# A change to a kernel

A Trainium2 kernel in Tile for eight cores. Each change is traced through the code before it is run; then its result is given, and at the end why.

## The inputs

From the reference program:

~~~python
D_MODEL = 2048
BATCH = 1
SEQ = 256
DEPTH = 2
MIX = D_MODEL
HALF = MIX // 2
HEAD_DIM = 128
N_HEADS = HALF // HEAD_DIM
POOL_WINDOWS = (2, 4, 8, 16)
POOL_GROUPS = len(POOL_WINDOWS)
POOL_GW = HALF // POOL_GROUPS
MOBA_BLOCK = 256
MOBA_TOPK = 3
MOBA_Q_CHUNK = 64
DSA_TOPK_MAX = 256
DSA_IDX_HEADS = 8
DSA_IDX_DIM = 64
DSA_Q_CHUNK = 128
CONV_WIDTH = 31
N_EVEN = (DEPTH + 1) // 2
N_ODD = DEPTH // 2
EVEN_WIDTHS = (HALF, HALF, HALF, HALF, MIX)
EVEN_IN = 4 * HALF + MIX
ODD_WIDTHS = (HALF, HALF, HALF, DSA_IDX_HEADS * DSA_IDX_DIM, DSA_IDX_HEADS, DSA_IDX_DIM, HALF, HALF, MIX)
ODD_IN = 5 * HALF + DSA_IDX_HEADS * DSA_IDX_DIM + DSA_IDX_HEADS + DSA_IDX_DIM + MIX
EPS = 1e-6
NEG_INF = -1e30
kernel_name = 'hybrid_pool_moba_dsa_conformer_trunk'
_drawn_inputs = setup_float32
def setup_float32(seed: int = 0) -> dict:
    key = jax.random.key(0)
    ks = jax.random.split(key, 18)
    f32 = jnp.float32
    def nrm(k, shape, s):
        return jax.random.normal(k, shape, f32) * s
    return {
        'x': nrm(ks[0], (BATCH, SEQ, D_MODEL), 1.0),
        'c': nrm(ks[1], (BATCH, D_MODEL), 1.0),
        'norm_g': 1.0 + nrm(ks[2], (DEPTH, D_MODEL), 0.02),
        'ada_w': nrm(ks[3], (DEPTH, D_MODEL, 3 * D_MODEL), 0.5 * D_MODEL ** -0.5),
        'ada_b': nrm(ks[4], (DEPTH, 3 * D_MODEL), 0.02),
        'w_out': nrm(ks[5], (DEPTH, MIX, D_MODEL), MIX ** -0.5),
        'ev_w_in': nrm(ks[6], (N_EVEN, D_MODEL, EVEN_IN), D_MODEL ** -0.5),
        'pool_w': nrm(ks[7], (N_EVEN, POOL_GROUPS, POOL_GW, POOL_GW), POOL_GW ** -0.5),
        'pool_scale': 1.0 + nrm(ks[8], (N_EVEN, HALF), 0.1),
        'moba_qn': 1.0 + nrm(ks[9], (N_EVEN, HEAD_DIM), 0.02),
        'moba_kn': 1.0 + nrm(ks[10], (N_EVEN, HEAD_DIM), 0.02),
        'od_w_in': nrm(ks[11], (N_ODD, D_MODEL, ODD_IN), D_MODEL ** -0.5),
        'dsa_qn': 1.0 + nrm(ks[12], (N_ODD, HEAD_DIM), 0.02),
        'dsa_kn': 1.0 + nrm(ks[13], (N_ODD, HEAD_DIM), 0.02),
        'conv_w': nrm(ks[14], (N_ODD, CONV_WIDTH, HALF), CONV_WIDTH ** -0.5),
        'conv_b': nrm(ks[15], (N_ODD, HALF), 0.02),
        'conv_ln_g': 1.0 + nrm(ks[16], (N_ODD, HALF), 0.02),
        'conv_ln_b': nrm(ks[17], (N_ODD, HALF), 0.02),
    }
def setup_float32(seed=0):
    import zlib
    import numpy as np
    out = dict(_drawn_inputs(seed))
    spreads = {}
    factors = {'norm_g': 5.089,
     'ada_b': 2.986,
     'pool_scale': 3.602,
     'moba_qn': 8.0,
     'moba_kn': 8.0,
     'dsa_qn': 8.0,
     'dsa_kn': 8.0,
     'conv_b': 8.0,
     'conv_ln_g': 8.0,
     'conv_ln_b': 8.0}
    for name, (base, spread) in spreads.items():
        noise = np.random.default_rng([zlib.crc32(name.encode()), seed]).standard_normal(out[name].shape)
        drawn = base * np.exp(spread * noise) if base else spread * noise
        out[name] = __import__('jax').numpy.asarray(drawn.astype(out[name].dtype))
    for name, factor in factors.items():
        out[name] = (out[name] * factor).astype(out[name].dtype)
    return out
def setup_inputs():
    return {k: jnp.asarray(v).astype(jnp.bfloat16) for k, v in setup_float32(0).items()}
~~~

## The kernel

This version passes the check below. Parts that the changes do not touch are left out, as marked.

~~~python
import contextlib
import math
import numpy as np
import concourse.bass as bass
from concourse import mybir
RG = [list(range(8))]
F32 = mybir.dt.float32
F32R = mybir.dt.float32r
F16 = mybir.dt.float16
BF16 = mybir.dt.bfloat16
AF = mybir.ActivationFunctionType
ALU = mybir.AluOpType
AX = mybir.AxisListType
C8 = ("core_a", "core_b", "hbm")
NEG = -1e30
YS = 1.0 / 16.0
XS = 1.0 / 16.0
def input_shard_spec():
    return {
        "norm_g": (None, C8),
        "w_out": (None, None, C8),
        "pool_w": (None, ("core_a", "core_b"), None, "hbm"),
        "pool_scale": (None, C8),
        "conv_w": (None, None, C8),
        "conv_b": (None, C8),
        "conv_ln_g": (None, C8),
        "conv_ln_b": (None, C8),
    }
def _tables():
    pos = np.arange(256)
    return np.where(pos[:, None] >= pos[None, :], 0.0, NEG).astype(np.float32).reshape(8, 32, 256)
def kernel(tc, ins, outs):
# ... lines 33 to 43 left out
    delt = np.tile(np.eye(32, dtype=np.float32), (4, 1))
    esel_d = nc.inline_tensor(esel.reshape(8, 256), name="tb_esel")
    delt_d = nc.inline_tensor(delt, name="tb_delt")
    sp, aq, gq = nc.sync, nc.scalar, nc.gpsimd
    PE, ACT, DVE, SPE = mybir.EngineType.PE, mybir.EngineType.Activation, mybir.EngineType.DVE, mybir.EngineType.SP
    pid = sp.partition_id()
    pida = aq.partition_id()
    pidv = nc.vector.partition_id()
    act = aq.activation
    V = nc.vector
    G = nc.gpsimd
    mm = nc.tensor.matmul
    SYNC = mybir.DependencyInfo(mybir.DependencyClass.Sync, mybir.DependencyReason.DATA)
    with (
        tc.tile_pool(name="sb", bufs=1) as sb,
        tc.tile_pool(name="wk", bufs=2) as wk,
        tc.tile_pool(name="ps", bufs=1, space=bass.MemoryType.PSUM) as ps,
        tc.manual_schedule(engines={PE, SPE, ACT, DVE}),
    ):
        def T(shape, dt, name, **k):
            return sb.tile(shape, dt, name=name, **k)
        def P(name, shape=(128, 512), dt=F32, tag="z", bufs=7):
            return ps.tile(list(shape), dt, name=name, tag=tag, bufs=bufs)
        wlog = []
        def wdma(dst, src, after=None, depth=3):
            i = sp.dma_start(out=dst, in_=src)
            if len(wlog) >= depth:
                tc.add_manual_dep(i.ins, wlog[-depth].ins.name, SYNC, reason="pace")
            if after is not None:
                tc.add_manual_dep(i.ins, after.ins.name, SYNC, reason="hold")
            wlog.append(i)
        ident = T([128, 128], F32, "ident")
        G.memset(ident[:], 1.0)
        G.affine_select(out=ident[:], in_=ident[:], pattern=[[-1, 128]], compare_op=ALU.is_equal, fill=0.0, base=0, channel_multiplier=1)
# ... lines 78 to 85 left out
        for t in range(2):
            G.dma_start(out=rows[20 + 6 * t : 26 + 6 * t, :], in_=abv[:, bass.ds(pidg * 256 + t * 128, 128)])
        G.dma_start(out=rows[16:20, :], in_=ins["norm_g"][:, :].rearrange("l (t p) -> (l t) p", p=128))
        x_n = [T([128, 2048], BF16, f"x_n{t}", tag=f"n{t}") for t in range(2)]
        for t in range(2):
            wdma(x_n[t][:], ins["x"][0, t * 128 : t * 128 + 128, :])
        nc.scalar.add_instruction(
            mybir.InstLoadActFuncSet(name=nc.get_next_instruction_name(), act_func_set_id=6, engine=ACT, ins=[], outs=[])
        )
        hcs = T([128, 2], F32, "hcs")
        aq.dma_start(out=hcs[:], in_=hc_d[bass.ds(pida, 1)].rearrange("o p c -> p (o c)"))
        rows2 = T([128, 128], BF16, "rows2")
        V.memset(rows2[:], 0.0)
        for i, nm in enumerate(("pool_scale", "moba_qn", "moba_kn", "dsa_qn", "dsa_kn", "conv_b", "conv_ln_g", "conv_ln_b")):
            G.dma_start(out=rows2[32 + i : 33 + i, :], in_=ins[nm][:, :])
        G.dma_start(out=rows2[40:71, :], in_=ins["conv_w"][0])
        ada = {}
        def ada_load(l, s, after=None, halves=(0, 1)):
            if halves[0] == 0:
                ada[l, s] = sb.tile([128, 16, 256], BF16, name=f"ada{l}{s}", tag="ada", bufs=3)
            src = ins["ada_w"][l].rearrange("(k p) n -> p k n", p=128)[:, :, bass.ds(pid * 256 + s * 2048, 256)]
            for h in halves:
                wdma(ada[l, s][:, h * 8 : h * 8 + 8, :], src[:, h * 8 : h * 8 + 8, :], after)
        ev = ins["ev_w_in"][0].rearrange("(k p) n -> p k n", p=128)
        od = ins["od_w_in"][0].rearrange("(k p) n -> p k n", p=128)
        wqk = T([128, 2, 16, 128], BF16, "wqk", tag="s8c")
        wu = T([128, 16, 256], BF16, "wu")
        wv = T([128, 16, 128], BF16, "wv", tag="s4b")
        wg = T([128, 2, 16, 128], BF16, "wg", tag="s8e")
        def ld(dst, src, off, n, after=None, halves=(0, 1)):
            for h in halves:
                wdma(dst[:, h * 8 : h * 8 + 8, :], src[:, h * 8 : h * 8 + 8, bass.ds(pid * n + off, n)], after)
        ada_load(0, 1)
        ld(wqk[:, 0], ev, 1024, 128, halves=(0,))
        ld(wqk[:, 1], ev, 2048, 128, halves=(0,))
        bias_s = T([128, 2, 256], BF16, "bias_s")
        band_s = T([128, 2, 256], F16, "band_s")
        pw = T([128, 2, 128], BF16, "pw")
        caus_s = T([32, 256], F32, "caus_s")
        esel_s = T([8, 256], F32, "esel_s")
        delt_s = T([128, 32], F32, "delt_s")
        eps = T([128, 1], F32, "eps")
        V.memset(eps[:], 1e-6)
        lnxs = T([128, 1], F32, "lnxs")
        V.memset(lnxs[:], -math.log(XS))
        lnxm = T([128, 1], F32, "lnxm")
        V.memset(lnxm[:], math.log(XS))
        lnys = T([128, 1], F32, "lnys")
        V.memset(lnys[:], math.log(YS))
        one_c = T([128, 1], F32, "one_c")
        V.memset(one_c[:], 1.0)
        wsrc = T([128, 512], BF16, "wsrc")
# ... lines 138 to 146 left out
        nwarm = [0]
        def warm(n):
            nwarm[0] += 1
            w = P(f"warm{nwarm[0]}")
            for _ in range(n):
                mm(w[:], ident_b[:], wsrc[:], start=True, stop=True)
        def sigmoid_of(dst, xc, lnf=None):
            act(dst, xc, AF.Exp, scale=-1.0)
            act(dst, dst, AF.Ln, bias=one_c[0 : dst.shape[0], :])
            if lnf is None:
                act(dst, dst, AF.Exp, scale=-1.0)
            else:
                act(dst, dst, AF.Exp, scale=-1.0, bias=lnf[:])
        class Exchange:
            open_block = None
            def __init__(self, outs):
                self.close()
                self.stack = contextlib.ExitStack()
                self.cc = self.stack.enter_context(tc.collective(replica_groups=RG, shared_outs=outs, sems=len(outs)))
                self.n = 0
                Exchange.open_block = self
            @staticmethod
            def close():
                if Exchange.open_block is not None:
                    Exchange.open_block.stack.close()
                    Exchange.open_block = None
            def send(self, dst, src, pattern="R p f -> S p R f", how="repeat"):
                sem = self.cc.sems[self.n]
                self.n += 1
                inc = self.cc.remote_dma_broadcast_einops(dst, src, remote_sem=sem, **{how: pattern})
                self.cc.wait_inc(sem, inc, acquire=[dst])
        warm(6)
        cp0 = P("cp0", (128, 16), BF16)
        nc.tensor.transpose(cp0[:], crow[:], ident_b[0:16, 0:16])
# ... lines 181 to 206 left out
        def copy_x(g, eng):
            eng(xT[:, 4 * g : 4 * g + 4, :], xps[g][:])
        mod = T([128, 2, 3, 2], F32, "mod")
        def ada_mm(l, s):
            pm = P(f"pm{l}{s}", (128, 2, 2), tag="pm", bufs=1)
            for t in range(2):
                for k in range(16):
                    mm(pm[:, t, :], ada[l, s][:, k, t * 128 : t * 128 + 128], cah[:, k, :], start=k == 0, stop=k == 15)
            return pm
        def ada_fin(l, s, pm):
            V.tensor_reduce(mod[:, l, s, :], pm[:], AX.X, ALU.add)
            o = 20 + l * 3 + s
            V.tensor_tensor(mod[:, l, s, :], mod[:, l, s, :], vec[:, o : o + 7 : 6], ALU.add)
        def ada_vec(l, s):
            ada_fin(l, s, ada_mm(l, s))
        def mk_a(dst, l):
            V.tensor_scalar(dst, mod[:, l, 1, :], XS, XS, ALU.mult, ALU.add)
            return V.tensor_tensor(dst, dst, vec[:, 16 + 2 * l : 18 + 2 * l], ALU.mult)
        def bcast_row(dst_ps, col2):
            for t in range(2):
                dg = wk.tile([128, 128], F32, name="dg", tag="dg")
                V.tensor_scalar(dg[:], ident[:], col2[:, t : t + 1], None, ALU.mult)
                mm(dst_ps[:, t * 128 : t * 128 + 128], ones[:], dg[:], start=True, stop=True)
        def stats(row_ps, col, l):
            lnv = wk.tile([128, 256], F32, name=f"lnv{l}", tag="lnv", bufs=1)
# ... lines 232 to 242 left out
        class Z:
            def __init__(self, nm, w, x, st):
                self.nm, self.w, self.x, self.st = nm, w, x, st
                self.z = P("z" + nm)
            def part(self, ks, first=True, x=None):
                for k in ks:
                    mm(self.z[:, 0:256], self.w[:, k, :], (x or self.x)(k)[:, 0:256], start=first and k == ks[0], stop=False)
                return self
            def whole(self, ks, first=True, last=True):
                for k in ks:
                    mm(self.z[:, 0:258], self.w[:, k, :], self.x(k)[:, 0:258], start=first and k == ks[0], stop=last and k == ks[-1])
                return self
            def shift(self):
                for k in range(16):
                    mm(self.z[:, 256:258], self.w[:, k, :], self.x(k)[:, 256:258], start=False, stop=k == 15)
                return self
            def bias(self):
                self.bp = wk.tile([128, 1], F32, name="bp" + self.nm, tag="bp")
                V.tensor_reduce(self.bp[:], self.z[:, 256:258], AX.X, ALU.add)
                return self
            def unscaled(self, dst):
                V.scalar_tensor_tensor(dst, self.st[0][:], self.bias().bp[:], self.z[:, 0:256], ALU.mult, ALU.add)
            def scaled(self):
                self.bias()
                t = wk.tile([128, 256], F32, name="zt" + self.nm, tag="zt")
                V.tensor_tensor(t[:], self.z[:, 0:256], self.st[1][:], ALU.mult)
                return t
        class QK:
            def __init__(self, src, nm, st):
                self.src, self.nm, self.sd2 = src, nm, st[3]
                self.sq = wk.tile([128, 256], F32R, name="sq" + nm, tag="sq")
                act(self.sq[:], src, AF.Square)
            def ssum(self):
                self.p = P("ssp" + self.nm)
                mm(self.p[:, 0:256], ones_r[:], self.sq[:], start=True, stop=False)
                mm(self.p[:, 0:256], ones_r[0:1, :], self.sd2[:], start=False, stop=True)
            def root(self):
                self.r = wk.tile([128, 256], F32, name="r" + self.nm, tag="qr")
                act(self.r[:], self.p[:, 0:256], AF.Ln, scale=1.0 / 128)
                act(self.r[:], self.r[:], AF.Exp, scale=-0.5)
            def fin(self, dst, col):
                self.root()
                V.scalar_tensor_tensor(dst, self.src, col, self.r[:], ALU.mult, ALU.mult)
        class Gate:
            def __init__(self, z, nm):
                t = z.scaled()
                self.c = T([128, 256], F32, "gc" + nm, tag="gc" + nm[1])
                self.s = T([128, 256], F32, "sg" + nm, tag="sg" + nm[1])
                V.tensor_scalar(self.c[:], t[:], z.bp[:], -40.0, ALU.add, ALU.max)
            def sig(self):
                sigmoid_of(self.s[:], self.c[:], lnys)
                return self
            def end(self):
                V.tensor_tensor(self.s[:], self.s[:], self.c[:], ALU.mult)
                return self.s[:]
        ada_vec(0, 1)
        mpay = T([128, 2], F32, "mpay")
        mp = mk_a(mpay[:], 0)
        mg = T([128, 8, 2], F32, "mg")
        bg = T([128, 8, 4], F16, "bg")
        ex = Exchange([mg[:], bg[:]])
        ex.send(mg[:], mpay[:])
        copy_x(0, V.tensor_copy)
        copy_x(1, nc.scalar.copy)
        copy_x(2, V.tensor_copy)
        copy_x(3, nc.scalar.copy)
        warm(10)
        sp.dma_start(out=caus_s[:], in_=caus_d[bass.ds(pid, 1)].rearrange("o q s -> q (o s)"))
        sp.dma_start(out=esel_s[:], in_=esel_d[:, :])
        sp.dma_start(out=delt_s[:], in_=delt_d[:, :])
        ld(wqk[:, 0], ev, 1024, 128, halves=(1,), after=mp)
        ld(wqk[:, 1], ev, 2048, 128, halves=(1,))
        ada_load(0, 0)
        ld(wg[:, 0], ev, 4096, 128)
        ld(wg[:, 1], ev, 5120, 128)
        for h in range(2):
            wdma(wu[:, h * 8 : h * 8 + 8, :], ev[:, h * 8 : h * 8 + 8, bass.ds((pid // 2) * 256, 256)])
        ld(wv, ev, 3072, 128)
        sp.dma_start(out=pw[:], in_=ins["pool_w"][0, 0].rearrange("(k p) n -> p k n", p=128))
        hh = T([128, 16, 258], F16, "hh", tag="s8b")
        hl = T([128, 16, 256], F16, "hl", tag="s8d")
        def mk_h(ks):
            for k in ks:
                A = mg[:, k // 2, k % 2 : k % 2 + 1]
                hi_k = act(hh[:, k, 0:256], xT[:, k, :], AF.Copy, scale=A)
                V.scalar_tensor_tensor(hl[:, k, :], xT[:, k, :], A, hh[:, k, 0:256], ALU.mult, ALU.subtract)
                if k == 0:
                    h0 = hi_k
            return h0
        xoT = T([128, 2, 256], F32, "xoT", tag="xoT")
        G.tensor_copy(xoT[:], xT[:, bass.ds(pidg * 2, 2), :])
        zqk = [Z("q0", wqk[:, 0], lambda k: hh[:, k, :], None), Z("k0", wqk[:, 1], lambda k: hh[:, k, :], None)]
        def qk_part(ks):
            for k in ks:
                for z in zqk:
                    mm(z.z[:, 0:256], z.w[:, k, :], hh[:, k, 0:256], start=k == 0, stop=False)
                    mm(z.z[:, 0:256], z.w[:, k, :], hl[:, k, :], start=False, stop=False)
        X0, X0l = lambda k: hh[:, k, :], lambda k: hl[:, k, :]
        h0 = mk_h(range(16))
        D = T([128, 2, 256], F32, "D", tag="sl")
        di = G.iota(D[:], [[-128, 2], [1, 256]], base=0, channel_multiplier=-1, allow_small_or_imprecise_dtypes=True)
        tc.add_manual_dep(di.ins, h0.ins.name, SYNC, reason="later")
        G.tensor_scalar(bias_s[:], D[:], hcs[:, 0:1], None, ALU.mult)
        G.affine_select(out=bias_s[:], in_=bias_s[:], pattern=[[128, 2], [-1, 256]], compare_op=ALU.is_ge, fill=NEG, base=0, channel_multiplier=1)
        rw = T([128, 256], F32, "rw", tag="tD")
        ri = G.iota(rw[:], [[1, 256]], base=1, channel_multiplier=0, allow_small_or_imprecise_dtypes=True)
        tc.add_manual_dep(ri.ins, h0.ins.name, SYNC, reason="later")
        G.tensor_scalar(rw[:], rw[:], hcs[:, 1:2], None, ALU.min)
# ... lines 351 to 358 left out
        V.tensor_tensor(bpay[:, :, 1], mod[:, 0, 0, :], bpay[:, :, 0], ALU.subtract)
        ex.send(bg[:], bpay[:].rearrange("p a b -> p (a b)"))
        qk_part(range(12, 16))
        st0 = stats(rp[:, 0:256], ssq[:], 0)
# ... lines 363 to 366 left out
        for t in range(2):
            di = G.tensor_scalar(D[:, t, :], D[:, t, :], hcs[:, 1:2], None, ALU.is_lt)
            tc.add_manual_dep(di.ins, b0.ins.name, SYNC, reason="later")
            G.tensor_tensor(D[:, t, :], D[:, t, :], rw[:], ALU.mult)
        G.affine_select(out=D[:], in_=D[:], pattern=[[-128, 2], [1, 256]], compare_op=ALU.is_ge, fill=0.0, base=0, channel_multiplier=-1)
# ... lines 372 to 374 left out
        yg0 = [T([128, 8, 256], F16, f"yg0{j}", tag=f"n{j}") for j in range(2)]
        ey0 = Exchange([yg0[0][:], yg0[1][:]])
        vp2 = P("vp2", (128, 128), BF16)
        nc.tensor.transpose(vp2[:], rows2[:], ident_b[:])
# ... lines 379 to 386 left out
        wo = [T([128, 16, 256], BF16, "wo0"), None]
        def wo_load(l, halves=(0, 1), after=None):
            if l:
                wo[1] = T([128, 16, 256], BF16, "wo1", tag="s8e")
            src = ins["w_out"][l].rearrange("(k p) n -> p k n", p=128)
            for h in halves:
                wdma(wo[l][:, h * 8 : h * 8 + 8, :], src[:, h * 8 : h * 8 + 8, :], after)
        ada_load(0, 2)
        ada_load(1, 1)
        wo_load(0)
        class Att:
            def __init__(self, nm, qT, kT):
                self.nm, self.qT, self.kT = nm, qT, kT
                self.pT = T([128, 2, 256], F16, "pT" + nm, tag="pT")
                self.s, self.p = [], []
            def scores(self, last=True):
                for t in range(2):
                    n = 128 * (t + 1)
                    s = P(f"s{self.nm}{t}")
                    mm(s[:, 0:n], self.qT[:, t * 128 : t * 128 + 128], self.kT[:, 0:n], start=True, stop=False)
                    mm(s[:, 0:n], ident_b[:], bias_s[:, t, 0:n], start=False, stop=last)
                    self.s.append(s)
            def mask(self, m):
                for t in range(2):
                    n = 128 * (t + 1)
                    mm(self.s[t][:, 0:n], idn[:], m[:, t, 0:n], start=False, stop=True)
            def softmax(self):
                self.st = []
                for t in range(2):
                    n = 128 * (t + 1)
                    s = self.s[t]
                    st = wk.tile([128, 4], F32, name=f"st{self.nm}{t}", tag="st")
                    V.tensor_reduce(st[:, 0:1], s[:, 0:n], AX.X, ALU.max, negate=True)
                    p = wk.tile([128, 256], F16, name=f"p{self.nm}{t}", tag="p")
                    act(p[:, 0:n], s[:, 0:n], AF.Exp, bias=st[:, 0:1], accum_out=st[:, 1:2])
                    self.p.append(p)
                    self.st.append(st)
            def norm(self):
                for t in range(2):
                    n = 128 * (t + 1)
                    st, p = self.st[t], self.p[t]
                    V.reciprocal(st[:, 2:3], st[:, 1:2])
                    V.tensor_scalar(p[:, 0:n], p[:, 0:n], st[:, 2:3], None, ALU.mult)
            def transp(self, cpy=V.tensor_copy):
                for t in range(2):
                    pp = P(f"pp{self.nm}{t}", (128, 2, 128), F16)
                    for u in range(t + 1):
                        nc.tensor.transpose(pp[:, u, :], self.p[t][:, u * 128 : u * 128 + 128], ident_h[:])
                    cpy(self.pT[:, 0 : t + 1, t * 128 : t * 128 + 128], pp[:, 0 : t + 1, :])
            def out(self, v):
                o = P("o" + self.nm)
                for t in range(2):
                    for u in range(t + 1):
                        mm(o[:, t * 128 : t * 128 + 128], v[:, u, :], self.pT[:, u, t * 128 : t * 128 + 128], start=u == 0, stop=u == t)
                return o
# ... lines 442 to 449 left out
        def mk_diag(js):
            for j in js:
                V.tensor_scalar(diag[:, j, :], ident_b[:], vec2[:, 40 + j : 41 + j], None, ALU.mult)
# ... lines 453 to 455 left out
        zg01.whole(range(16))
        for i, d in enumerate((qT0, kT0)):
            nqk[i].ssum()
            nqk[i].fin(d[:], qs[:, i : i + 1])
        us = T([128, 2, 2, 256], F16, "us")
        def u_rows(t):
            zu = P(f"zu{t}")
            for k in range(16):
                mm(zu[:, 0:256], hh[:, k, t * 128 : t * 128 + 128], wu[:, k, :], start=k == 0, stop=k == 15)
            return zu
        def u_out(t, zu):
            act(us[:, 0, t, :], zu[:, 0:256], AF.Copy, scale=st0[2][:, t : t + 1])
            V.scalar_tensor_tensor(us[:, 1, t, :], zu[:, 0:256], st0[2][:, t : t + 1], us[:, 0, t, :], ALU.mult, ALU.subtract)
# ... lines 469 to 485 left out
        for t in range(2):
            if t == 1:
                dT = T([128, 2, 2, 256], F16, "dT", tag="dT")
                dp = P("dp")
                for c in range(2):
                    for i in range(2):
                        for u in range(2):
                            mm(dp[:, c * 256 : c * 256 + 256], us[:, i, u, c * 128 : c * 128 + 128], band_s[:, u, :], start=i + u == 0, stop=i + u == 2)
                nc.scalar.copy(dT[:, 0].rearrange("p a b -> p (a b)"), dp[:])
                V.tensor_tensor(dT[:, 1].rearrange("p a b -> p (a b)"), dp[:], dT[:, 0].rearrange("p a b -> p (a b)"), ALU.subtract)
            for k in range(16):
# ... lines 497 to 503 left out
        y00 = V.scalar_tensor_tensor(ypay0[0][:], yp[:, 0:256], vec2[:, 32:33], sg00, ALU.mult, ALU.mult)
        ey0.send(yg0[0][:], ypay0[0][:])
        bvp = P("bvp0")
        for k in range(16):
            mm(bvp[:, 0:2], wv[:, k, :], hh[:, k, 256:258], start=k == 0, stop=k == 15)
        bv0 = T([128, 1], F32, "bv0")
        V.tensor_reduce(bv0[:], bvp[:, 0:2], AX.X, ALU.add)
        o0 = a0.out(vs)
        y01 = V.scalar_tensor_tensor(ypay0[1][:], o0[:, 0:256], bv0[:], sg01, ALU.add, ALU.mult)
        ey0.send(yg0[1][:], ypay0[1][:])
        warm(2)
        ada_vec(0, 2)
        gate0 = T([128, 2], F32, "gate0")
        V.tensor_scalar(gate0[:], mod[:, 0, 2, :], 1.0 / YS, None, ALU.mult)
        warm(2)
        ada_vec(1, 1)
        A1 = T([128, 2], F32, "A1")
        mk_a(A1[:], 1)
        warm(1)
        mk_diag(range(16, 31))
        xos = [P("xo0"), P("xo1")]
        for f in range(2):
            for r in range(8):
                mm(xos[f][:, 0:256], wo[0][:, r, f * 128 : f * 128 + 128], yg0[0][:, r, :], start=r == 0, stop=False)
        wix = T([128, 2, 648], BF16, "wix")
        wz = T([128, 5, 16, 128], BF16, "wz", tag="s20")
        wzg = T([128, 2, 16, 128], BF16, "wzg", tag="s8d")
        wdma(wix[:, :, 0:584], od[:, bass.ds(pid * 2, 2), 3072:3656], after=y01)
        sp.dma_start(out=wix[:, :, 584:648], in_=od[:, bass.ds(pid * 2, 2), 3592:3656])
        ada_load(1, 0)
        x1 = T([128, 2, 256], F32, "x1")
        sq1 = T([128, 2, 256], F32R, "sq1", tag="sl")
        xhi = [T([128, 256], F16, f"xhi{f}") for f in range(2)]
        xlo = T([128, 2, 256], F16, "xlo")
        blo = T([128, 2, 2], F16, "blo")
        xgh2 = T([128, 2, 8, 258], F16, "xgh", tag="h01")
        xgh = [xgh2[:, f] for f in range(2)]
        bg1 = T([128, 8, 4], F16, "bg1")
        sqg = T([8, 256], F32, "sqg")
        qpr = T([128, 8, 192], F32, "qpr", tag="h23")
        bsg = T([128, 8, 6], F32, "bsg")
        kig = T([128, 8, 32], F32, "kig")
        mkg = T([32, 8, 256], BF16, "mkg", tag="s4")
        clg = T([8, 512], F32, "clg")
        ex1 = Exchange([xgh[0][:, :, 0:256], xgh[1][:, :, 0:256], sqg[:], qpr[:], bg1[:], bsg[:], kig[:], clg[:], mkg[:]])
        CT = [(0, 128), (128, 128), (256, 128), (384, 128), (520, 128), (512, 128)]
        pay = T([128, 8, 192], F32, "pay", tag="s8b")
        G.memset(pay[:, :, 160:192], 0.0)
        bsum = T([128, 6], F32, "bsum")
        G.memset(bsum[:], 0.0)
        zix = []
        def idx(f, lo):
            src = xlo[:, f, :] if lo else xhi[f][:]
            for j, (c, m) in enumerate(CT):
                mm(zix[j // 2][0:m, j % 2 * 256 : j % 2 * 256 + 256], wix[:, f, c : c + m], src, start=f + lo + j % 2 == 0, stop=f + lo == 2 and j % 2 == 1)
        for f in range(2):
            for r in range(8):
                mm(xos[f][:, 0:256], wo[0][:, 8 + r, f * 128 : f * 128 + 128], yg0[1][:, r, :], start=False, stop=r == 7)
            V.scalar_tensor_tensor(x1[:, f, :], xos[f][:, 0:256], gate0[:, f : f + 1], xoT[:, f, :], ALU.mult, ALU.add)
            xi = act(xhi[f][:], x1[:, f, :], AF.Copy, scale=A1[:, f : f + 1])
            ex1.send(xgh[f][:, :, 0:256], xhi[f][:])
            act(sq1[:, f, :], x1[:, f, :], AF.Square)
        zix += [P(f"zix{i}") for i in range(3)]
        sqp = P("sqp")
        for f in range(2):
            V.scalar_tensor_tensor(xlo[:, f, :], x1[:, f, :], A1[:, f : f + 1], xhi[f][:], ALU.mult, ALU.subtract)
        idx(0, 0)
        idx(0, 1)
        for f in range(2):
            mm(sqp[0:1, 0:256], ones_r[:, 0:1], sq1[:, f, :], start=f == 0, stop=f == 1)
        idx(1, 0)
        idx(1, 1)
        sqr = T([1, 256], F32, "sqr")
        sqi = nc.scalar.copy(sqr[:], sqp[0:1, 0:256])
        ex1.send(sqg[:], sqr[:], "R p f -> S (R p) f")
        nc.scalar.copy(pay[:, :, 0:64].rearrange("p s (j q) -> p j s q", j=2), zix[0][:].rearrange("p (j s q) -> p j s q", j=2, s=8))
        V.tensor_copy(pay[:, :, 64:128].rearrange("p s (j q) -> p j s q", j=2), zix[1][:].rearrange("p (j s q) -> p j s q", j=2, s=8))
        nc.scalar.copy(pay[:, :, 128:160], zix[2][:, 0:256].rearrange("p (s q) -> p s q", s=8))
        V.tensor_copy(pay[0:8, :, 160:192], zix[2][0:8, 256:512].rearrange("p (s q) -> p s q", s=8))
        ex1.send(qpr[:], pay[:], "R p S f -> S p R f", "rearrange")
        ada_vec(1, 0)
        V.tensor_copy(blo[:, :, 0], mod[:, 1, 0, :])
        xl = V.tensor_tensor(blo[:, :, 1], mod[:, 1, 0, :], blo[:, :, 0], ALU.subtract)
        ex1.send(bg1[:], blo[:].rearrange("p a b -> p (a b)"))
        x1n = T([128, 2, 256], F32, "x1n", tag="xoT")
        xnp = P("xnp", (128, 2, 256))
        for t in range(2):
            for f in range(2):
                nc.tensor.transpose(xnp[:, t, f * 128 : f * 128 + 128], x1[:, f, t * 128 : t * 128 + 128], ident[:])
        nc.scalar.copy(x1n[:], xnp[:])
        warm(4)
        bix = P("bix")
        for j, (c, m) in enumerate(CT):
            for f in range(2):
                mm(bix[0:m, 2 * j : 2 * j + 2], wix[:, f, c : c + m], blo[:, f, :], start=j + f == 0, stop=j + f == 6)
        V.tensor_reduce(bsum[:, 0:5], bix[:, 0:10].rearrange("p (j b) -> p j b", b=2), AX.X, ALU.add)
        bsi = V.tensor_reduce(bsum[0:8, 5:6], bix[0:8, 10:12], AX.X, ALU.add)
        ex1.send(bsg[:], bsum[:])
        Q = T([128, 8, 32], F32, "Q")
        G.memset(Q[:], 0.0)
        ZO = {"q": 0, "k": 1024, "v": 2048, "ga": 3656, "gb": 4680, "g0": 5704, "g1": 6728}
        ZI = {"gb": 0, "ga": 1, "q": 2, "k": 3, "v": 4, "g0": 5, "g1": 6}
        def ldz(nm, **k):
            ld(wz[:, ZI[nm]] if ZI[nm] < 5 else wzg[:, ZI[nm] - 5], od, ZO[nm], 128, **k)
        ldz("gb", halves=(0,))
        ldz("gb", after=sqi, halves=(1,))
        ldz("ga", after=bsi)
        for f in range(2):
            V.tensor_copy(xgh[f][:, :, 256:258], bg1[:, :, 2 * f : 2 * f + 2])
        rcp = P("rcp")
        for t in range(2):
            mm(rcp[:, t : t + 1], sqg[:, t * 128 : t * 128 + 128], ones[0:8, 0:1], start=True, stop=True)
        stp = P("stp")
        mm(stp[:, 0:256], ones[0:8, :], sqg[:], start=True, stop=True)
        st1 = stats(stp[:, 0:256], rcp[:, 0:2], 1)
        sd1, rs1, rsc = st1[0], st1[1], st1[2]
        sdo = T([128, 32], F32, "sdo")
        nc.scalar.copy(sdo[:], sd1[:, bass.ds(pida * 32, 32)])
        rso = T([128, 32], F32, "rso")
        nc.scalar.copy(rso[:], rs1[:, bass.ds(pida * 32, 32)])
        KS = [range(8), range(8, 16)]
        def Z1(nm):
            w = wz[:, ZI[nm]] if ZI[nm] < 5 else wzg[:, ZI[nm] - 5]
            z = Z("1" + nm, w, lambda k: xgh[k % 2][:, k // 2, :], st1)
            z.half = lambda f: z.whole(KS[f], first=f == 0, last=f == 1)
            return z
        class Lift:
            def __init__(self, z):
                self.st = z.st
                self.t = wk.tile([128, 258], F32, name="lz" + z.nm, tag="lz")
                nc.scalar.copy(self.t[:], z.z[:, 0:258])
                self.b = wk.tile([128, 1], F32, name="lb" + z.nm, tag="lb")
                G.tensor_tensor(self.b[:], self.t[:, 256:257], self.t[:, 257:258], ALU.add)
            def unscaled(self, dst):
                G.tensor_scalar(dst, self.st[0][:], self.b[:], None, ALU.mult)
                G.tensor_tensor(dst, dst, self.t[:, 0:256], ALU.add)
            def scaled(self):
                G.tensor_tensor(self.t[:, 0:256], self.t[:, 0:256], self.st[1][:], ALU.mult)
                G.tensor_scalar(self.t[:, 0:256], self.t[:, 0:256], self.b[:], None, ALU.add)
                return self.t[:, 0:256]
        wsel = T([128, 2, 32], F32, "wsel")
        zgb, zga = Z1("gb"), Z1("ga")
        zgb.part(KS[0]).part(KS[1], first=False)
        for k in range(16):
            mm(zgb.z[:, 256:258], zgb.w[:, k, :], bg1[:, k // 2, k % 2 * 2 : k % 2 * 2 + 2], start=False, stop=k == 15)
        qsum = T([128, 198], F32, "qsum")
        V.tensor_reduce(qsum[:, 192:198], bsg[:].rearrange("p r f -> p f r"), AX.X, ALU.add)
        V.tensor_reduce(qsum[:, 128:160], qpr[:, :, 128:160].rearrange("p r f -> p f r"), AX.X, ALU.add)
        kio = T([128, 32], F32, "kio")
        V.scalar_tensor_tensor(kio[:], sdo[:], qsum[:, 196:197], qsum[:, 128:160], ALU.mult, ALU.add)
        kii = V.tensor_tensor(kio[:], kio[:], rso[:], ALU.mult)
        ex1.send(kig[:], kio[:])
        gbc = T([128, 256], F32, "gbc", tag="tC")
        V.tensor_scalar(gbc[:], zgb.scaled()[:], zgb.bp[:], -40.0, ALU.add, ALU.max)
        eg = T([128, 256], F32, "eg", tag="tD")
        sigmoid_of(eg[:], gbc[:])
        V.tensor_reduce(qsum[:, 160:192], qpr[:, :, 160:192].rearrange("p r f -> p f r"), AX.X, ALU.add)
        qsi = V.tensor_reduce(qsum[:, 0:128], qpr[:, :, 0:128].rearrange("p r f -> p f r"), AX.X, ALU.add)
        for nm in ("q", "k", "v", "g1"):
            ldz(nm, after=kii)
        ldz("g0")
        qb = T([128, 4, 32], F32, "qb")
        V.tensor_tensor(qb[:], sdo[:].unsqueeze(1).to_broadcast([128, 4, 32]), qsum[:, 192:196].unsqueeze(2).to_broadcast([128, 4, 32]), ALU.mult)
        for h in range(2):
            hs = slice(64 * h, 64 * h + 64)
            V.tensor_tensor(Q[hs, h : h + 7 : 2, :], qb[hs], qsum[hs, 0:128].rearrange("p (a b) -> p a b", a=4), ALU.add)
        wi_own = T([8, 32], F32, "wi_own")
        V.scalar_tensor_tensor(wi_own[:], sdo[0:8, :], qsum[0:8, 197:198], qsum[0:8, 160:192], ALU.mult, ALU.add)
        warm(2)
        zga.half(0).half(1)
        V.tensor_tensor(eg[:], eg[:], rs1[:], ALU.mult)
        up = T([128, 286], F16, "up")
        V.memset(up[:, 0:30], 0.0)
        zga.bias()
        V.scalar_tensor_tensor(gbc[:], sd1[:], zga.bp[:], zga.z[:, 0:256], ALU.mult, ALU.add)
        V.tensor_tensor(up[:, 30:286], gbc[:], eg[:], ALU.mult)
        lg = T([128, 2, 256], F32, "lg", tag="sl")
        for a in range(2):
            lp = P(f"lp{a}")
            mm(lp[:, 0:256], Q[:, a * 4 : a * 4 + 4, :].rearrange("p a b -> p (a b)"), kig[:].rearrange("p a b -> p (a b)"), start=True, stop=True)
            act(lg[:, a, :], lp[:, 0:256], AF.Relu)
        wp2 = P("wp2")
        for a in range(2):
            mm(wp2[:, a * 32 : a * 32 + 32], esel_s[:, a * 128 : a * 128 + 128], wi_own[:], start=True, stop=True)
        zq1 = Z1("q").half(0)
        for a in range(2):
            V.tensor_tensor(wsel[:, a, :], wp2[:, a * 32 : a * 32 + 32], delt_s[:], ALU.mult)
        scp = P("scp")
        for a in range(2):
            mm(scp[0:32, 0:256], wsel[:, a, :], lg[:, a, :], start=a == 0, stop=a == 1)
        score = T([32, 256], F32, "score")
        V.tensor_tensor(score[:], scp[0:32, 0:256], caus_s[:], ALU.add)
        work = T([32, 256], F32, "work")
        for i in range(8):
            src = work if i else score
            m8 = wk.tile([32, 8], F32, name=f"m8{i}", tag="m8")
            V.max(m8[:], src[:])
            V.match_replace(work[:], m8[:], src[:], -3.0e38)
        mskb = T([32, 256], BF16, "mskb")
        mki = V.tensor_tensor(mskb[:], work[:], score[:], ALU.is_equal)
# ... lines 704 to 724 left out
        clp = P("clp")
        mm(clp[0:1, :], ones_r[:, 0:1], cv[:], start=True, stop=True)
        zk1.half(1)
        clr = T([1, 512], F32, "clr")
        cli = nc.scalar.copy(clr[:], clp[0:1, :])
        act(cvf[:], cp[:, 0:256], AF.Identity, bias=vec2[:, 37:38])
        ex1.send(clg[:], clr[:], "R p f -> S (R p) f")
        ex1.send(mkg[:], mskb[:])
        ada_load(1, 2, after=mki, halves=(0,))
        msk = T([128, 2, 256], BF16, "msk", tag="dT")
        for rr in range(4):
            sp.dma_start(out=msk[32 * rr : 32 * rr + 32, :, :], in_=mkg[:, rr : rr + 5 : 4, :])
        ada_load(1, 2, halves=(1,))
        wo_load(1)
        yg1 = [T([128, 8, 256], F16, f"yg1{j}", tag=f"n{j}") for j in range(2)]
        ey1 = Exchange([yg1[1][:], yg1[0][:]])
        zk1.unscaled(kz[:])
        nk = QK(kz[:], "k1", st1)
# ... lines 743 to 745 left out
        def v_rows(t):
            for f in range(2):
                for r in range(8):
                    mm(zv1[:, t * 128 : t * 128 + 128], xgh[f][:, r, t * 128 : t * 128 + 128], wv1[:, 2 * r + f, :], start=(f, r) == (0, 0), stop=(f, r) == (1, 7))
        v_rows(0)
        ctp = P("ctp")
        mm(ctp[:], ones[0:8, :], clg[:], start=True, stop=True)
        nk.ssum()
        nk.fin(kT1[:], qs[:, 3:4])
        v_rows(1)
        warm(2)
        mu = T([128, 256], F32, "mu")
        act(mu[:], ctp[:, 0:256], AF.Copy, scale=1.0 / 1024)
# ... lines 759 to 774 left out
        V.scalar_tensor_tensor(yn[:], yn[:], vec2[:, 38:39], va[:], ALU.mult, ALU.mult)
        V.tensor_scalar(yn[:], yn[:], vec2[:, 39:40], -40.0, ALU.add, ALU.max)
        yc = T([128, 256], F32, "yc")
        act(yc[:], yn[:], AF.Exp, scale=-1.0)
# ... lines 779 to 783 left out
        a1.norm()
        V.tensor_tensor(yc[:], g11.s[:], yc[:], ALU.add)
        act(yc[:], yc[:], AF.Exp, scale=-1.0, bias=lnys[:])
        ypay1 = [T([128, 256], F16, f"ypay1{j}") for j in range(2)]
        zg0 = Z1("g0").half(0).half(1)
        a1.transp(nc.scalar.copy)
        bvp = P("bvp")
        for f in range(2):
            for r in range(8):
                mm(bvp[:, 0:2], wv1[:, 2 * r + f, :], xgh[f][:, r, 256:258], start=(f, r) == (0, 0), stop=(f, r) == (1, 7))
        bv = T([128, 1], F32, "bv")
        g10 = Gate(zg0, "10").sig()
        V.tensor_tensor(ypay1[1][:], yn[:], yc[:], ALU.mult)
        ey1.send(yg1[1][:], ypay1[1][:])
        V.tensor_reduce(bv[:], bvp[:, 0:2], AX.X, ALU.add)
        pm12 = ada_mm(1, 2)
        o1 = a1.out(vn)
        warm(5)
        oc = T([128, 256], F32, "oc", tag="tC")
        V.scalar_tensor_tensor(oc[:], o1[:, 0:256], bv[:], g10.c[:], ALU.add, ALU.mult)
        ada_fin(1, 2, pm12)
        gate1 = T([128, 2], F32, "gate1")
        V.tensor_scalar(gate1[:], mod[:, 1, 2, :], 1.0 / YS, None, ALU.mult)
        gp = P("gp")
        bcast_row(gp[:, 0:256], gate1)
        gb1 = T([128, 256], F32, "gb1")
        V.tensor_tensor(ypay1[0][:], oc[:], g10.s[:], ALU.mult)
        ey1.send(yg1[0][:], ypay1[0][:])
        nc.scalar.copy(gb1[:], gp[:, 0:256])
        warm(2)
        og2 = T([128, 2, 8, 256], BF16, "og", tag="h01")
        og = [og2[:, t] for t in range(2)]
        eo = Exchange([og[0], og[1]])
        xf = [P("xf0"), P("xf1")]
        for t in range(2):
            for r in range(8):
                mm(xf[t][:, 0:256], yg1[1][:, r, t * 128 : t * 128 + 128], wo[1][:, 8 + r, :], start=r == 0, stop=False)
        ov = outs[0][0].rearrange("(t p) (r n) -> p t r n", p=128, n=256)
        for t in range(2):
            for r in range(8):
                mm(xf[t][:, 0:256], yg1[0][:, r, t * 128 : t * 128 + 128], wo[1][:, r, :], start=False, stop=r == 7)
            tt = wk.tile([128, 256], F32, name="tt", tag="zt")
            V.tensor_tensor(tt[:], xf[t][:, 0:256], gb1[:], ALU.mult)
            opay = T([128, 256], BF16, f"opay{t}")
            V.tensor_tensor(opay[:], tt[:], x1n[:, t, :], ALU.add)
            eo.send(og[t], opay[:])
        Exchange.close()
        for t in range(2):
            sp.dma_start(out=ov[:, t], in_=og[t])
~~~

## The check

Each version is built for the chip and then run in the instruction-level simulator with its race detector on. The run must end, and the outputs must be finite and agree with the reference within bounds. A version can fail by a data race, a semaphore race, a deadlock, NaN or inf, wrong values, a read of memory that it has not written, or a refusal by the build. The simulator fills memory that was never written with NaN and refuses most reads of bytes that still belong to an earlier tile. Tile gives a tile its slot at its first write; tiles of one tag take their slots in the order in which the code first writes them, while other ready work may be reordered; a deadlock over slots is found when the kernel is built.

## Change 1, to the kernel above

~~~diff
--- before.py
+++ after.py
@@ -122,7 +122,7 @@
         band_s = T([128, 2, 256], F16, "band_s")
         pw = T([128, 2, 128], BF16, "pw")
         caus_s = T([32, 256], F32, "caus_s")
-        esel_s = T([8, 256], F32, "esel_s")
+        esel_s = T([128, 256], F32, "esel_s")
         delt_s = T([128, 32], F32, "delt_s")
         eps = T([128, 1], F32, "eps")
         V.memset(eps[:], 1e-6)
@@ -308,7 +308,7 @@
         copy_x(3, nc.scalar.copy)
         warm(10)
         sp.dma_start(out=caus_s[:], in_=caus_d[bass.ds(pid, 1)].rearrange("o q s -> q (o s)"))
-        sp.dma_start(out=esel_s[:], in_=esel_d[:, :])
+        sp.dma_start(out=esel_s[64:72, :], in_=esel_d[:, :])
         sp.dma_start(out=delt_s[:], in_=delt_d[:, :])
         ld(wqk[:, 0], ev, 1024, 128, halves=(1,), after=mp)
         ld(wqk[:, 1], ev, 2048, 128, halves=(1,))
@@ -525,11 +525,12 @@
         for f in range(2):
             for r in range(8):
                 mm(xos[f][:, 0:256], wo[0][:, r, f * 128 : f * 128 + 128], yg0[0][:, r, :], start=r == 0, stop=False)
-        wix = T([128, 2, 648], BF16, "wix")
+        wix = T([128, 2, 584], BF16, "wix")
         wz = T([128, 5, 16, 128], BF16, "wz", tag="s20")
         wzg = T([128, 2, 16, 128], BF16, "wzg", tag="s8d")
-        wdma(wix[:, :, 0:584], od[:, bass.ds(pid * 2, 2), 3072:3656], after=y01)
-        sp.dma_start(out=wix[:, :, 584:648], in_=od[:, bass.ds(pid * 2, 2), 3592:3656])
+        wdma(wix[:, :, 0:512], od[:, bass.ds(pid * 2, 2), 3072:3584], after=y01)
+        sp.dma_start(out=wix[:, :, 512:576], in_=od[:, bass.ds(pid * 2, 2), 3592:3656])
+        sp.dma_start(out=wix[:, :, 576:584], in_=od[:, bass.ds(pid * 2, 2), 3584:3592])
         ada_load(1, 0)
         x1 = T([128, 2, 256], F32, "x1")
         sq1 = T([128, 2, 256], F32R, "sq1", tag="sl")
@@ -540,22 +541,22 @@
         xgh = [xgh2[:, f] for f in range(2)]
         bg1 = T([128, 8, 4], F16, "bg1")
         sqg = T([8, 256], F32, "sqg")
-        qpr = T([128, 8, 192], F32, "qpr", tag="h23")
-        bsg = T([128, 8, 6], F32, "bsg")
+        qpr = T([128, 8, 160], F32, "qpr", tag="h23")
+        bsg = T([128, 8, 5], F32, "bsg")
         kig = T([128, 8, 32], F32, "kig")
         mkg = T([32, 8, 256], BF16, "mkg", tag="s4")
         clg = T([8, 512], F32, "clg")
-        ex1 = Exchange([xgh[0][:, :, 0:256], xgh[1][:, :, 0:256], sqg[:], qpr[:], bg1[:], bsg[:], kig[:], clg[:], mkg[:]])
-        CT = [(0, 128), (128, 128), (256, 128), (384, 128), (520, 128), (512, 128)]
-        pay = T([128, 8, 192], F32, "pay", tag="s8b")
-        G.memset(pay[:, :, 160:192], 0.0)
-        bsum = T([128, 6], F32, "bsum")
+        ex1 = Exchange([xgh[0][:, :, 0:256], xgh[1][:, :, 0:256], sqg[:], qpr[:], bg1[:], bsg[:], kig[0:64], kig[64:128], clg[:], mkg[:]])
+        CT = [(0, 128), (128, 128), (256, 128), (384, 128), (512, 72)]
+        pay = T([128, 8, 160], F32, "pay", tag="s8b")
+        G.memset(pay[64:128, :, 128:160], 0.0)
+        bsum = T([128, 5], F32, "bsum")
         G.memset(bsum[:], 0.0)
         zix = []
         def idx(f, lo):
             src = xlo[:, f, :] if lo else xhi[f][:]
             for j, (c, m) in enumerate(CT):
-                mm(zix[j // 2][0:m, j % 2 * 256 : j % 2 * 256 + 256], wix[:, f, c : c + m], src, start=f + lo + j % 2 == 0, stop=f + lo == 2 and j % 2 == 1)
+                mm(zix[j // 2][0:m, j % 2 * 256 : j % 2 * 256 + 256], wix[:, f, c : c + m], src, start=f + lo + j % 2 == 0, stop=f + lo == 2 and (j % 2 == 1 or j == 4))
         for f in range(2):
             for r in range(8):
                 mm(xos[f][:, 0:256], wo[0][:, 8 + r, f * 128 : f * 128 + 128], yg0[1][:, r, :], start=False, stop=r == 7)
@@ -578,8 +579,7 @@
         ex1.send(sqg[:], sqr[:], "R p f -> S (R p) f")
         nc.scalar.copy(pay[:, :, 0:64].rearrange("p s (j q) -> p j s q", j=2), zix[0][:].rearrange("p (j s q) -> p j s q", j=2, s=8))
         V.tensor_copy(pay[:, :, 64:128].rearrange("p s (j q) -> p j s q", j=2), zix[1][:].rearrange("p (j s q) -> p j s q", j=2, s=8))
-        nc.scalar.copy(pay[:, :, 128:160], zix[2][:, 0:256].rearrange("p (s q) -> p s q", s=8))
-        V.tensor_copy(pay[0:8, :, 160:192], zix[2][0:8, 256:512].rearrange("p (s q) -> p s q", s=8))
+        nc.scalar.copy(pay[0:72, :, 128:160], zix[2][0:72, 0:256].rearrange("p (s q) -> p s q", s=8))
         ex1.send(qpr[:], pay[:], "R p S f -> S p R f", "rearrange")
         ada_vec(1, 0)
         V.tensor_copy(blo[:, :, 0], mod[:, 1, 0, :])
@@ -593,11 +593,11 @@
         nc.scalar.copy(x1n[:], xnp[:])
         warm(4)
         bix = P("bix")
-        for j, (c, m) in enumerate(CT):
+        for j, (c, m) in [(j, CT[j]) for j in (0, 4, 1, 2, 3)]:
             for f in range(2):
-                mm(bix[0:m, 2 * j : 2 * j + 2], wix[:, f, c : c + m], blo[:, f, :], start=j + f == 0, stop=j + f == 6)
-        V.tensor_reduce(bsum[:, 0:5], bix[:, 0:10].rearrange("p (j b) -> p j b", b=2), AX.X, ALU.add)
-        bsi = V.tensor_reduce(bsum[0:8, 5:6], bix[0:8, 10:12], AX.X, ALU.add)
+                mm(bix[0:m, 2 * j : 2 * j + 2], wix[:, f, c : c + m], blo[:, f, :], start=j + f == 0, stop=j == 3 and f == 1)
+        V.tensor_reduce(bsum[:, 0:4], bix[:, 0:8].rearrange("p (j b) -> p j b", b=2), AX.X, ALU.add)
+        bsi = V.tensor_reduce(bsum[0:72, 4:5], bix[0:72, 8:10], AX.X, ALU.add)
         ex1.send(bsg[:], bsum[:])
         Q = T([128, 8, 32], F32, "Q")
         G.memset(Q[:], 0.0)
@@ -646,29 +646,28 @@
         zgb.part(KS[0]).part(KS[1], first=False)
         for k in range(16):
             mm(zgb.z[:, 256:258], zgb.w[:, k, :], bg1[:, k // 2, k % 2 * 2 : k % 2 * 2 + 2], start=False, stop=k == 15)
-        qsum = T([128, 198], F32, "qsum")
-        V.tensor_reduce(qsum[:, 192:198], bsg[:].rearrange("p r f -> p f r"), AX.X, ALU.add)
+        qsum = T([128, 160], F32, "qsum")
+        bs = T([128, 5], F32, "bs")
+        V.tensor_reduce(bs[:], bsg[:].rearrange("p r f -> p f r"), AX.X, ALU.add)
         V.tensor_reduce(qsum[:, 128:160], qpr[:, :, 128:160].rearrange("p r f -> p f r"), AX.X, ALU.add)
         kio = T([128, 32], F32, "kio")
-        V.scalar_tensor_tensor(kio[:], sdo[:], qsum[:, 196:197], qsum[:, 128:160], ALU.mult, ALU.add)
-        kii = V.tensor_tensor(kio[:], kio[:], rso[:], ALU.mult)
-        ex1.send(kig[:], kio[:])
+        V.scalar_tensor_tensor(kio[0:72], sdo[0:72], bs[0:72, 4:5], qsum[0:72, 128:160], ALU.mult, ALU.add)
+        kii = V.tensor_tensor(kio[0:64], kio[0:64], rso[0:64], ALU.mult)
+        for h in range(2):
+            ex1.send(kig[64 * h : 64 * h + 64], kio[0:64])
         gbc = T([128, 256], F32, "gbc", tag="tC")
         V.tensor_scalar(gbc[:], zgb.scaled()[:], zgb.bp[:], -40.0, ALU.add, ALU.max)
         eg = T([128, 256], F32, "eg", tag="tD")
         sigmoid_of(eg[:], gbc[:])
-        V.tensor_reduce(qsum[:, 160:192], qpr[:, :, 160:192].rearrange("p r f -> p f r"), AX.X, ALU.add)
         qsi = V.tensor_reduce(qsum[:, 0:128], qpr[:, :, 0:128].rearrange("p r f -> p f r"), AX.X, ALU.add)
         for nm in ("q", "k", "v", "g1"):
             ldz(nm, after=kii)
         ldz("g0")
         qb = T([128, 4, 32], F32, "qb")
-        V.tensor_tensor(qb[:], sdo[:].unsqueeze(1).to_broadcast([128, 4, 32]), qsum[:, 192:196].unsqueeze(2).to_broadcast([128, 4, 32]), ALU.mult)
+        V.tensor_tensor(qb[:], sdo[:].unsqueeze(1).to_broadcast([128, 4, 32]), bs[:, 0:4].unsqueeze(2).to_broadcast([128, 4, 32]), ALU.mult)
         for h in range(2):
             hs = slice(64 * h, 64 * h + 64)
             V.tensor_tensor(Q[hs, h : h + 7 : 2, :], qb[hs], qsum[hs, 0:128].rearrange("p (a b) -> p a b", a=4), ALU.add)
-        wi_own = T([8, 32], F32, "wi_own")
-        V.scalar_tensor_tensor(wi_own[:], sdo[0:8, :], qsum[0:8, 197:198], qsum[0:8, 160:192], ALU.mult, ALU.add)
         warm(2)
         zga.half(0).half(1)
         V.tensor_tensor(eg[:], eg[:], rs1[:], ALU.mult)
@@ -684,7 +683,7 @@
             act(lg[:, a, :], lp[:, 0:256], AF.Relu)
         wp2 = P("wp2")
         for a in range(2):
-            mm(wp2[:, a * 32 : a * 32 + 32], esel_s[:, a * 128 : a * 128 + 128], wi_own[:], start=True, stop=True)
+            mm(wp2[:, a * 32 : a * 32 + 32], esel_s[64:72, a * 128 : a * 128 + 128], kio[64:72, :], start=True, stop=True)
         zq1 = Z1("q").half(0)
         for a in range(2):
             V.tensor_tensor(wsel[:, a, :], wp2[:, a * 32 : a * 32 + 32], delt_s[:], ALU.mult)
@@ -810,7 +809,6 @@
         V.tensor_tensor(ypay1[0][:], oc[:], g10.s[:], ALU.mult)
         ey1.send(yg1[0][:], ypay1[0][:])
         nc.scalar.copy(gb1[:], gp[:, 0:256])
-        warm(2)
         og2 = T([128, 2, 8, 256], BF16, "og", tag="h01")
         og = [og2[:, t] for t in range(2)]
         eo = Exchange([og[0], og[1]])
~~~

### Trace

1. The diff, hunk by hunk.
 - `esel_s` goes from [8,256] to [128,256] F32, and its DMA now fills `esel_s[64:72, :]`.
 - `wix` goes from 648 to 584 columns. Its load is three DMAs: 0:512, 512:576, 576:584.
 - `qpr` goes from 192 to 160 columns (tag h23), `pay` likewise (tag s8b), and `bsg`/`bsum` from 6 to 5.
 - `ex1` lists `kig[0:64], kig[64:128]`, so ten outputs and ten semaphores instead of nine.
 - `CT` has five entries, the last `(512, 72)`. The stop rule in `idx` is changed.
 - One ACT copy takes rows 0:72 of `zix[2]` into `pay`; the DVE copy of 8 rows is gone.
 - `bix` runs j in order 0,4,1,2,3, and its two reductions change.
 - `qsum` is [128,160], `bs` [128,5] is new, `kio` covers 72 rows, and two sends fill `kig`. `wi_own` is gone.
 - `wp2` multiplies `esel_s[64:72]` by `kio[64:72]`.
 - The last `warm(2)` is removed.

2. `esel_s`. Does any read touch rows that are never written? The one printed reader is `esel_s[64:72, a * 128 : a * 128 + 128]`, exactly the rows the DMA fills from the [8,256] table. Per-partition size stays 1024 bytes, so the space cost is unchanged.

3. `wix` columns. The source layout follows ODD_WIDTHS: 3072:3584 indexer queries, 3584:3592 head weights, 3592:3656 indexer key. The new tile holds queries at 0:512, key at 512:576 and weights at 576:584. The spans 512+64+8 = 584 fill it completely. The largest column read is 512+72 = 584. The two unpaced DMAs write disjoint columns of an untagged tile, and Tile makes the matmuls wait for all three. In bounds and fully written.

4. `idx` by hand.
 - idx(0,0): j=0 gives start 0+0+0==0, true, on `zix[0][0:128, 0:256]`. j=1 has no start and writes columns 256:512, whose bits j=0 cleared, so it overwrites. j=2 and j=3 repeat this in `zix[1]`. j=4 has j%2=0, start true, on `zix[2][0:72, 0:256]`.
 - idx(0,1) and idx(1,0): f+lo=1, no start, all accumulate.
 - idx(1,1): f+lo=2. Stop is true for j=1, 3 and, by the new clause, 4.
 Does the 72-row start leave stale bits? The Trainium skill's PSUM page says `first_mm` clears ⌈M/32⌉·32 partitions of the bank. That is 0:96, which covers the 72 rows. Only those rows are read. Closed.

5. `pay`. Writers of columns 128:160 are `G.memset(pay[64:128, :, 128:160], 0.0)` and then the ACT copy into `pay[0:72, ...]`. Rows 0:64 come from ACT, 64:72 from the memset and then ACT, 72:128 from the memset. Could the memset land after the copy and zero the head weights? Both write rows 64:72 of one tile, so Tile records a write-after-write dependency in code order and emits the wait. Columns 0:128 have the two old copies over all partitions. Thus `ex1.send(qpr[:], pay[:], ...)` reads 160 written columns, matching `qpr`'s f of 160. GpSimd touches only SBUF here.

6. Exchange order. `send` takes `self.cc.sems[self.n]`. Order: xgh[0] 0, xgh[1] 1, sqg 2, qpr 3, bg1 4, bsg 5, kig low 6, kig high 7, clg 8, mkg 9. Ten sends against a list of ten outputs, in the listed order. Each semaphore gets one send's increment, so no wait can be met by another send. The two halves of `kig` are disjoint partitions of one tile. The `lp` matmul reads `kig[:]` whole, so it depends on both acquires. The high half copies source partitions 0:64 to 64:128. Can the remote DMA change partition? The `sqg` send, pattern "S (R p) f", already puts a one-row source at row R, so the helper places data at another partition.

7. `bix` with the new order.
 - j=0, f=0: start, M=128, clears the bank in all four quadrants and writes columns 0:2. f=1 accumulates.
 - j=4: M=72, columns 8:10, bits clear, so f=0 overwrites and f=1 accumulates.
 - j=1, 2, 3: columns 2:4, 4:6, 6:8. Stop is at j=3, f=1 with M=128.
 Does an unwritten cell get read? `bix[:, 0:8]` is written on 128 rows by j=0..3. `bix[0:72, 8:10]` is written by j=4. The first reduction gives 4 outputs to `bsum[:, 0:4]`, the second one output to `bsum[0:72, 4:5]`. Rows 72:128 of column 4 keep the zero memset. `bsum` is fully written before its send.

8. `kio` and the values. `bs` sums `bsg` over r into 5 columns; `qsum[:, 128:160]` sums `qpr` over 8 sources on all rows, with zeros at 72:128. `kio[0:72] = sdo * bs[:,4] + qsum`. Rows 0:64 are the key sums and 64:72 the head weights, each with its own bias row, since `bix` columns 8:10 used the same `wix` columns. Next, `kio[0:64]` is multiplied by `rso`. Must the weights also be scaled? The old `wi_own` had no `rso` factor, and rows 64:72 stay unscaled, so the value is the same. All inputs start at partition 0, so no two SBUF inputs lie in different quadrants.

9. Copies of the key. The old columns 520:648 carried the key twice, so `kig` held it on both halves. Now `kig[64:128]` gets the same `kio[0:64]`. `Q` puts even heads on rows 0:64 and odd heads on 64:128, so the product is unchanged. Both sends follow `kii` as readers of `kio[0:64]`. `qb` reads `bs[:, 0:4]`, formerly `qsum[:, 192:196]`, the same four biases. `qsum[:, 0:128]` is still reduced before `Q`.

10. `wp2`. Is a contraction over partitions 64:72 legal? Both operands start at partition 64, and the Trainium skill's TensorE page allows row tiles at 0/32/64/96 that match the operands' start. Output starts at 0, M=128, N=32, both fp32. That page's neighbour PSUM warns about different row tiles writing one bank: both `wp2` matmuls use row tile 64, and two live tiles never share a bank. The bank's previous tile must be released by its reader before `wp2` is written, and `wsel` reads `wp2` before its next tenant. No collision. `kio[64:72]` was written by the 72-row DVE instruction, which the matmul waits for.

11. Removed `warm(2)`. Its only product is an unread PSUM tile of tag z; nothing waits on it. `xf0` and `xf1` each shift by one slot, and no reader keeps a further tile alive. No slot cycle arises. `wi_own` has no remaining printed reader, and `qsi` is still assigned. `stats` is partly left out, but the change does not touch its inputs.

12. Space. `wix` shrinks by 256 bytes, `qsum` by 152, `wi_own` vanishes; `bs` adds 20 bytes before padding. `qpr` and `pay` shrink within their tags. No growth that matters.

13. Weighing. No fault was found. The riskiest new access is the row-tile-64 matmul on `esel_s[64:72]` and `kio[64:72]`, closed by `V.scalar_tensor_tensor(kio[0:72], ...)` and the DMA into `esel_s[64:72, :]`. Second is the split `kig` output, closed by the ten-for-ten semaphore count. What remains open is a builder check on partition-sliced shared outputs. A pass is expected.

Verdict before the run: it passes the check (chance of passing: 84 in 100).

### Result

The version passed the check.

## Why change 1 passed

A near version read memory that it had not written, or went out of bounds:

~~~text
concourse.bass_interp.WorkerFailure: Worker process crashed during simulation: 1 (exit code 1), 2 (exit code 1), 3 (exit code 1), 4 (exit code 1), 5 (exit code 1), 6 (exit code 1), 7 (exit code 1), 8 (exit code 1)
Worker 1 raised RuntimeError: Attempt to read data for psum tensor bix_1079 (id: 44) accessed memory that's potentially conflicting with
- xo1_919 (line 66, id: 36)
(The other workers' errors are in this exception's `raised`, and on stderr.)
~~~

From that version to this one:

~~~diff
--- before.py
+++ after.py
@@ -594,7 +594,7 @@
         warm(4)
         bix = P("bix")
-        for j, (c, m) in sorted(enumerate(CT), key=lambda e: (e[0] + 1) % 5):
+        for j, (c, m) in [(j, CT[j]) for j in (0, 4, 1, 2, 3)]:
             for f in range(2):
-                mm(bix[0:m, 2 * j : 2 * j + 2], wix[:, f, c : c + m], blo[:, f, :], start=j == 4 and f == 0, stop=j == 3 and f == 1)
+                mm(bix[0:m, 2 * j : 2 * j + 2], wix[:, f, c : c + m], blo[:, f, :], start=j + f == 0, stop=j == 3 and f == 1)
         V.tensor_reduce(bsum[:, 0:4], bix[:, 0:8].rearrange("p (j b) -> p j b", b=2), AX.X, ALU.add)
         bsi = V.tensor_reduce(bsum[0:72, 4:5], bix[0:72, 8:10], AX.X, ALU.add)
@@ -810,5 +810,4 @@
         ey1.send(yg1[0][:], ypay1[0][:])
         nc.scalar.copy(gb1[:], gp[:, 0:256])
-        warm(2)
         og2 = T([128, 2, 8, 256], BF16, "og", tag="h01")
         og = [og2[:, t] for t in range(2)]
~~~

The easiest place to break was `bix`. Its last `CT` entry is `(512, 72)`, so that matmul names only 72 partitions, while `bix[:, 0:8]` is read on all 128.

In the passing order j=0 comes first with m=128, and `start=j + f == 0` makes it the one start in the bank. By the PSUM skill page a start clears the bank over the 32-row quadrants it writes, here all four. Columns 2:10 are then clear everywhere, each later f=0 matmul overwrites and f=1 adds.

The near version sorted by `(e[0] + 1) % 5`, so j=4 ran first with `start=j == 4 and f == 0`. Its 72 rows round up to 0:96. Rows 96:128 got no start, so j=0..3 would add there wherever the written-bits of an earlier tile were still set. The message names this: the read for `bix_1079` conflicts with `xo1_919`, an earlier tile. That the failing access is in rows 96:128 (or, if the simulator counts only written rows, 72:128) is likely; the message gives no rows. The other line that differs, `warm(2)`, is issued on the PE long after `bix` is read, so it cannot bear on this access.

The row-64 matmul holds because `esel_s[64:72, :]` and `kio[0:72]` are written under those names and both operands start at partition 64. The ten sends match ten listed outputs, and a reader of `kig` waits for both acquires.

On a chip. No chip run of this version is shown, and a pass in the simulator leaves that open.

The trace in hindsight. The forecast was right. Step 7 decided it: j=0 starts with M=128, "clears the bank in all four quadrants". It did not ask what a 72-row start would have left uncleared, which is the near version's fault.

Step 12's numbers hold: `wix` loses 64 BF16 columns in each of 2 blocks, 64 × 2 × 2 = 256 bytes; `qsum` loses 38 × 4 = 152; `bs` adds 5 × 4 = 20 before padding.

The result settles step 13's doubt, a "builder check on partition-sliced shared outputs": the build accepted `kig[0:64], kig[64:128]`. Step 6's partition-moving send rested on the `sqg` precedent and also ran.

To carry over. When matmuls of different M write different columns of a PSUM bank under one start, check that the start is on the first matmul issued and that its partitions, rounded up to 32, cover every row the later ones write.
